# A change to a kernel

A Trainium2 kernel in Tile for eight cores. Each change is traced through the code before it is run; then its result is given, and at the end why.

## The inputs

From the reference program:

~~~python
D_MODEL = 1024
BATCH = 1
SEQ = 512
DEPTH = 2
PLE_DIM = 256
GRID_W = 64
EPS = 1e-6
ROPE_THETA = 10000.0
HA = 4
DH_A = 64
DV_A = 2 * DH_A
WIDTH_A = HA * DV_A
QBLK = 128
CB = 512
CONV_W = 31
HC = 8
DC = 64
WIDTH_C = HC * DC
NA_KR = 8
NA_KC = 16
D_FF = int(math.ceil(8 * D_MODEL / 3 / 256) * 256)
COLS = [
    HA * 2 * DH_A,
    HA * 2 * DH_A,
    WIDTH_A,
    2 * CB,
    WIDTH_C,
    WIDTH_C,
    WIDTH_C,
    3 * D_MODEL,
]
SPLITS = list(np.cumsum(COLS)[:-1].tolist())
D_IN = int(sum(COLS))
kernel_name = "hybrid_diffattn_conformer_natten_block"
_drawn_inputs = setup_float32
def setup_float32(seed: int = 0) -> dict:
    key = jax.random.key(0)
    ks = iter(jax.random.split(key, 32))
    L, D = DEPTH, D_MODEL
    def nrm(shape, scale):
        return jax.random.normal(next(ks), shape, jnp.float32) * scale
    def gain(shape):
        return 1.0 + nrm(shape, 0.02)
    return {
        "x": nrm((BATCH, SEQ, D), 1.0),
        "p": nrm((DEPTH, BATCH, SEQ, PLE_DIM), 1.0),
        "norm_mix": gain((L, D)),
        "w_in": nrm((L, D, D_IN), D ** -0.5),
        "lam_q1": nrm((L, DH_A), 0.1),
        "lam_k1": nrm((L, DH_A), 0.1),
        "lam_q2": nrm((L, DH_A), 0.1),
        "lam_k2": nrm((L, DH_A), 0.1),
        "subln_g": gain((L, DV_A)),
        "conv_w": nrm((L, CONV_W, 1, CB), CONV_W ** -0.5),
        "conv_b": nrm((L, CB), 0.02),
        "cln_g": gain((L, CB)),
        "cln_b": nrm((L, CB), 0.02),
        "rpb": nrm((L, HC, 2 * NA_KR - 1, 2 * NA_KC - 1), 0.02),
        "w_br_a": nrm((L, WIDTH_A, D), WIDTH_A ** -0.5),
        "w_br_b": nrm((L, CB, D), CB ** -0.5),
        "w_br_c": nrm((L, WIDTH_C, D), WIDTH_C ** -0.5),
        "w_o": nrm((L, D, D), D ** -0.5),
        "norm_ffn": gain((L, D)),
        "w_ffn_gate": nrm((L, D, D_FF), D ** -0.5),
        "w_ffn_up": nrm((L, D, D_FF), D ** -0.5),
        "w_ffn_down": nrm((L, D_FF, D), D_FF ** -0.5),
        "norm_ple": gain((L, D)),
        "w_ple_in": nrm((L, PLE_DIM, D), PLE_DIM ** -0.5),
        "w_ple_gate": nrm((L, D, D), D ** -0.5),
        "norm_final": gain((D,)),
    }
def setup_float32(seed=0):
    import zlib
    import numpy as np
    out = dict(_drawn_inputs(seed))
    spreads = {}
    factors = {'norm_mix': 2.743,
     'subln_g': 5.781,
     'conv_b': 3.297,
     'cln_g': 5.805,
     'cln_b': 6.187,
     'rpb': 8.0,
     'norm_ffn': 3.454,
     'norm_ple': 8.0,
     'norm_final': 2.804}
    for name, (base, spread) in spreads.items():
        noise = np.random.default_rng([zlib.crc32(name.encode()), seed]).standard_normal(out[name].shape)
        drawn = base * np.exp(spread * noise) if base else spread * noise
        out[name] = __import__('jax').numpy.asarray(drawn.astype(out[name].dtype))
    for name, factor in factors.items():
        out[name] = (out[name] * factor).astype(out[name].dtype)
    return out
def setup_inputs():
    return {k: jnp.asarray(v).astype(jnp.bfloat16) for k, v in setup_float32(0).items()}
~~~

## The kernel

This version passes the check below. Parts that the changes do not touch are left out, as marked.

~~~python
import math
import numpy as np
import ml_dtypes
import concourse.bass as bass
from concourse import mybir
L, S, D, FF = 2, 512, 1024, 2816
F = 352
EPS = 1e-6
CORES = ("core_a", "core_b", "hbm")
BF = mybir.dt.bfloat16
I32 = mybir.dt.int32
F32 = mybir.dt.float32
FR = mybir.dt.float32r
# ... lines 14 to 17 left out
HALF = 256
# ... lines 19 to 72 left out
def kernel(tc, ins, outs):
# ... lines 74 to 83 left out
    def pool(name, bufs, space=None):
        cm = tc.sbuf_pool(name=name, bufs=bufs) if space is None else (
            tc.psum_pool(name=name, bufs=bufs) if space == "psum" else
            tc.tile_pool(name=name, bufs=bufs, space=bass.MemoryType.DRAM))
        pools.append(cm)
# ... lines 89 to 92 left out
    wk = pool("wk", 2)
    ps = pool("ps", 1, "psum")
    dr = pool("dr", 1, "dram")
    def mm(name, shape=None, dt=F32):
        return ps.tile(shape or [128, 512], dt, name=name, tag="mm", bufs=5)
    def tpt(name, shape, dt=BF):
        return ps.tile(shape, dt, name=name, tag="tp", bufs=2)
    def stt(name, shape):
        return ps.tile(shape, F32, name=name, tag="st", bufs=1)
# ... lines 102 to 119 left out
    def load(out, in_):
        d = nc.sync.dma_start(out=out, in_=in_)
        loads.append(d)
# ... lines 123 to 129 left out
    win, wbra, wbc, wo, wg, wu, wd, wpi, wpg = ([None] * L for _ in range(9))
# ... lines 131 to 134 left out
    def load_win(l, names):
        w = ins["w_in"][l]
        win[l] = win[l] or {}
        for nm, c0, off, n in SEGS:
            if nm not in names:
                continue
            pk, o = PACK.get(nm, (nm, 0))
# ... lines 142 to 146 left out
            for a in range(n // 64):
                b = 8 // (n // 64)
                load(out=t[:, a * b:(a + 1) * b, o:o + n], in_=wv[:, a * b:(a + 1) * b, bass.ds(off, n)])
    MIXSEGS = ("k", "q", "a", "g", "qc", "kc", "vc", "v")
    GATESEGS = ("g0", "g1", "g2")
    def load_mid(l):
# ... lines 153 to 157 left out
        wo[l] = wts.tile([128, 8, 128], BF, name=f"wo{l}", tag=f"wo{l}")
        for a in range(2):
            load(out=wo[l][:, 4 * a:4 * a + 4], in_=ins["w_o"][l].rearrange("(k p) c -> p k c", p=128)[:, 4 * a:4 * a + 4])
    def load_ffn(l):
# ... lines 162 to 164 left out
        for a in range(4):
            for b, nm in enumerate(("w_ffn_gate", "w_ffn_up")):
                load(out=wgu[:, b, 2 * a:2 * a + 2], in_=ins[nm][l].rearrange("(k p) c -> p k c", p=128)[:, 2 * a:2 * a + 2])
# ... lines 168 to 182 left out
        load(out=wpi[l][:], in_=ins["w_ple_in"][l].rearrange("(k p) c -> p k c", p=128))
    cfr = cst.tile([128, 384], FR, name="cft")
    load_win(0, ("k",))
    load_x(2, nc.sync)
    load_x(3, nc.sync)
    load_win(0, ("a", "g"))
    identf = cfr[:, 0:128]
    rotf = cfr[:, 128:256]
    onesf = cfr[:, 256:384]
    nc.gpsimd.tensor_copy(identf, ident)
    nc.gpsimd.tensor_copy(rotf, idt[:, 128:256])
    nc.gpsimd.memset(onesf.bitcast(F32), 1.0)
    load_win(0, ("q",))
    load_win(0, ("qc", "kc"))
    tab = cst.tile([128, 2, S], F32, name="tabt")
    for a in range(2):
        nc.sync.dma_start(out=tab[:, a], in_=tab_d[:, a, :])
    cb = cst.tile([128, cb_np.shape[1] - 256], BF, name="cbt")
    nc.sync.dma_start(out=cb[:], in_=cb_d[:, 256:])
    onecol = cb[:, 0:1]
    sel2 = cb[:, 2:4]
    i2 = cb[:, 4:68]
    mask = cb[:, 68:68 + 768].rearrange("p (t r c) -> p t r c", t=3, r=8)
    nc.sync.dma_start(out=rows[8:9, :], in_=ins["norm_mix"][1:2, bass.ds(pid * 128, 128)])
    nc.sync.dma_start(out=rows[9:11, :], in_=ins["norm_ffn"][:, :])
    nc.sync.dma_start(out=rows[11:13, :], in_=ins["norm_ple"][:, :])
    nc.sync.dma_start(out=rows[13:14, :], in_=ins["norm_final"][:].rearrange("(a b) -> a b", a=1))
    nc.sync.dma_start(out=rows[14:16, :], in_=ins["subln_g"][:, :])
    nc.sync.dma_start(out=rows[16:18, 0:64], in_=ins["conv_b"][:, :])
    nc.sync.dma_start(out=rows[18:20, 0:64], in_=ins["cln_g"][:, :])
    nc.sync.dma_start(out=rows[20:22, 0:64], in_=ins["cln_b"][:, :])
    for i, nm in enumerate(("lam_q1", "lam_k1", "lam_q2", "lam_k2")):
        nc.sync.dma_start(out=rows[22 + 2 * i:24 + 2 * i, 0:64], in_=ins[nm][:, :])
    load_win(0, ("vc", "v"))
    cwr = cst.tile([16, L, 128], BF, name="cwr")
    nc.vector.memset(cwr[:], 0.0)
    for l in range(L):
        w = ins["conv_w"][l].rearrange("t a c -> (t a c)")
        g.dma_start(out=cwr[0:15, l, :], in_=w[0:1920].rearrange("(i c) -> i c", c=128))
        g.dma_start(out=cwr[15:16, l, 0:64], in_=w[1920:1984].rearrange("(i c) -> i c", c=64))
    pad = dr.tile([L, 544], BF, name="rpbpad")
    g.dma_start(out=pad[:, :], in_=zero_d[:, :])
    late = [g.dma_start(out=pad[:, 16:16 + 465], in_=ins["rpb"][:, 0].rearrange("l a b -> l (a b)"))]
# ... lines 226 to 232 stand in the diff
    load_mid(0)
    load_p(0)
    mhalf = cst.tile([128, 4], F32, name="mhalf")
    nc.vector.memset(mhalf[:], -0.5)
    def rsqrt_s(v, n, nm, tail=False, add=None, first=None):
        r = wk.tile([128, n], FR, name=f"r_{nm}", tag=f"nwr{n}", bufs=6)
        if add is not None:
            behind(nc.gpsimd.tensor_tensor(out=v, in0=v, in1=add, op=ALU.add), first)
        last = nc.gpsimd.tensor_tensor(out=r[:], in0=v, in1=mhalf[:, 0:n], op=ALU.pow)
        return (r, last) if tail else r
    order = tc.manual_schedule(engines={mybir.EngineType.PE})
    order.__enter__()
    B = {("cs", 0): rcv.tile([128, 8, 8], F32, name="r_cs")}
    for h in range(2):
        B["y", h] = rcv.tile([128, 8, 384], BF, name=f"r_y{h}")
        for st in ("m", "x2", "x4"):
            B[st, h] = rcv.tile([128, 8, HALF], BF, name=f"r_{st}{h}")
        B["x2s", h] = rcv.tile([128, 8, 2], F32, name=f"r_x2s{h}")
    CA, C1, C2_ = (0, 0, 256), (1, 0, 128), (1, 128, 128)
    for c in (CA, C1, C2_):
        h, o, n = c
        for st in ("d", "x3"):
            B[st, h, o] = rcv.tile([128, 8, n], BF, name=f"r_{st}{h}_{o}")
        for st in ("x3s", "x4s"):
            B[st, h, o] = rcv.tile([128, 8, n // 128], F32, name=f"r_{st}{h}_{o}")
    keys = list(B)
    R = {(k[0], l) + k[1:]: B[k] for l in range(L) for k in keys}
    slots = list(R) + [("x4", l, h, o) for l in range(L) for h, o, n in (CA, C1, C2_)]
    semof = {k: i for i, k in enumerate(slots)}
    def after(ins, anchor):
        tc.add_manual_dep(ins.ins, anchor.ins.name, mybir.DependencyInfo(
            mybir.DependencyClass.Sync, mybir.DependencyReason.DATA), reason="not before the data is due")
    def behind(ins, earlier):
        tc.add_manual_dep(ins.ins, earlier.ins.name, mybir.DependencyInfo(
            mybir.DependencyClass.NoSync, mybir.DependencyReason.DATA), reason="issue order")
    zp = cst.tile([128, 544], BF, name="zp")
    nc.vector.memset(zp[:], 0.0)
    def warm(n):
        t = tpt("wm", [128, 512], F32)
        for _ in range(n):
            nc.tensor.matmul(t[:], lhsT=zp[:, 0:128], rhs=zp[:, 0:512], start=True, stop=True)
    warm(6)
    vp = tpt("vp0", [128, 8])
    nc.tensor.transpose(vp[:], rows0[:], ident[0:8, 0:8])
    vec0 = cst.tile([128, 8], F32, name="vec0")
    nc.vector.tensor_copy(vec0[:], vp[:])
    ssl = cst.tile([128, 4], F32, name="ssl")
    hi = wk.tile([128, 8, S], BF, name="hi", tag="big")
    xa = wts.tile([128, 5, S], FR, name="xa", tag="wgu")
    xb = wk.tile([128, 4, S], FR, name="xb", tag="big")
    xf = [xa[:, k, :] if k < 4 else xb[:, k - 4, :] for k in range(8)]
    wf, rs0 = {}, []
    for nm, tags in (("k", ("wo1", "wbc1")), ("q", ("wpg1", "pin"))):
        wf[nm] = [(cst if tg == "pin" else wts).tile([128, 4, 128], FR, name=f"wf_{nm}{i}", tag=tg)
# ... lines 287 to 293 stand in the diff
    dve, act = [], []
    def load_half(h):
        xt[h] = [mm("xt", [128, 4, HALF], BF) for _ in range(2)]
        for ii in range(2):
            i = 2 * h + ii
            jk = wk.tile([128, D], BF, name="jk", tag="dee")
            if ii:
                dve.append(nc.vector.scalar_tensor_tensor(out=jk[:], in0=xrow[:, i, :], scalar=1.0, in1=xrow[:, i, :],
                                                          op0=ALU.mult, op1=ALU.mult, accum_out=ssl[:, i:i + 1]))
            else:
                act.append(nc.scalar.activation(jk[:], xrow[:, i, :], ACTF.Square, accum_out=ssl[:, i:i + 1]))
            for k in range(8):
                nc.tensor.transpose(xt[h][k // 4][:, k % 4, 128 * ii:128 * ii + 128], xrow[:, i, 128 * k:128 * k + 128], ident)
        hc = slice(HALF * h, HALF * h + HALF)
        dve.append(nc.vector.tensor_tensor(out=xa[:, 0:4, hc], in0=xt[h][0][:], in1=vec0[:, 0:4].unsqueeze(2).to_broadcast([128, 4, HALF]),
                                           op=ALU.mult))
        v = ssl[:, 2 * h:2 * h + 2]
        dve.append(nc.vector.tensor_scalar(out=v, in0=v, scalar1=1.0 / D, scalar2=EPS, op0=ALU.mult, op1=ALU.add))
        rs0.append(rsqrt_s(v, 2, "x0"))
        for k in range(4):
            act.append(nc.scalar.activation(xb[:, k, hc], xt[h][1][:, k, :], ACTF.Copy, scale=vec0[:, 4 + k:5 + k]))
        dve.append(nc.vector.tensor_copy(hi[:, 0:4, hc], xa[:, 0:4, hc].bitcast(F32)))
        act.append(nc.scalar.copy(hi[:, 4:8, hc], xb[:, :, hc].bitcast(F32)))
        for q in (dve, act):
            for a_, b_ in zip(q, q[1:]):
                behind(b_, a_)
            del q[:-1]
    load_half(0)
    warm(6)
    def bcast(rs, nm, n=HALF, copy=True):
        bp = stt("bp", [128, n])
        for i in range(n // 128):
            nc.tensor.matmul(bp[:, 128 * i:128 * i + 128], lhsT=rs[:, i:i + 1].to_broadcast([128, 128]),
                             rhs=identf, start=True, stop=True)
        if not copy:
            return bp
        rb = wk.tile([128, n], F32, name="rb_" + nm, tag="rb", bufs=5)
        nc.scalar.copy(rb[:], bp[:])
        return rb
    xres = cst.tile([128, S], F32, name="xres")
    def setup_res():
        xp = tpt("xp", [128, S])
        for i in range(4):
            nc.tensor.transpose(xp[:, 128 * i:128 * i + 128], xrow[:, i, bass.ds(pid * 128, 128)], ident)
        nc.scalar.copy(xres[:], xp[:])
    an = []
    for j in range(4):
# ... lines 341 to 344 left out
        an.append(t)
# ... lines 346 to 351 left out
    def setup_small():
# ... lines 353 to 355 left out
        prod = cst.tile([64, 4], FR, name="prod")
        nc.vector.tensor_tensor(out=prod[:, 0:2], in0=vec[0:64, 22:24], in1=vec[0:64, 24:26], op=ALU.mult)
        nc.vector.tensor_tensor(out=prod[:, 2:4], in0=vec[0:64, 26:28], in1=vec[0:64, 28:30], op=ALU.mult)
# ... lines 359 to 361 left out
        return prod
    def setup_lam(prod):
        lp = stt("lp", [128, 4])
        nc.tensor.matmul(lp[:], lhsT=onesf[0:64, :], rhs=prod[:], start=True, stop=True)
        le = cst.tile([128, 4], F32, name="le")
        nc.scalar.activation(le[:], lp[:], ACTF.Exp)
        nc.vector.tensor_tensor(out=nlam[:], in0=le[:, 2:4], in1=le[:, 0:2], op=ALU.subtract)
        for l in range(L):
            li = 0.8 - 0.6 * math.exp(-0.3 * l)
            nc.vector.tensor_scalar(out=nlam[:, l:l + 1], in0=nlam[:, l:l + 1], scalar1=-li, scalar2=None, op0=ALU.add)
            nc.vector.tensor_scalar(out=subg[:, l:l + 1], in0=vec[:, 14 + l:15 + l], scalar1=(1.0 - li) * math.sqrt(128.0), scalar2=None, op0=ALU.mult)
    cdiag, bm = [None] * L, [None] * L
    def setup_conv(l):
        cp = tpt("cp", [128, 16])
        nc.tensor.transpose(cp[:], cwr[:, l, :], ident[0:16, 0:16])
        cw = cst.tile([128, 16], BF, name=f"cw{l}")
        nc.vector.tensor_scalar(out=cw[:], in0=cp[:], scalar1=0.5, scalar2=None, op0=ALU.mult)
        dg = cst.tile([128, 8, 2, 64], BF, name=f"dg{l}")
        for a in range(2):
            nc.gpsimd.tensor_tensor(out=dg[:, :, a, :], in0=i2.unsqueeze(1).to_broadcast([128, 8, 64]),
                                    in1=cw[:, 8 * a:8 * a + 8].unsqueeze(2).to_broadcast([128, 8, 64]), op=ALU.mult)
        cdiag[l] = dg
    def setup_bias(l):
        bp = mm("bt", [128, 8, 48])
        for r in range(8):
            nc.tensor.matmul(bp[:], lhsT=hot[:, r, :], rhs=shf[:, l, r:r + 8, :], start=(r == 0), stop=(r == 7))
        t = cst.tile([128, 3, 8, 32], BF, name=f"bm{l}")
        for kind, o in enumerate((16, 8, 0)):
            nc.vector.tensor_tensor(out=t[:, kind], in0=bp[:, :, o:o + 32], in1=mask[:, kind], op=ALU.add)
        bm[l] = t
    pin = [None] * L
    def ple_in(l):
        pT = wk.tile([128, 2, S], BF, name="pT", tag="dee")
        for k in range(2):
            tp = mm("ptp", [128, S], BF)
            for i in range(4):
                nc.tensor.transpose(tp[:, 128 * i:128 * i + 128], prow[l][:, i, 128 * k:128 * k + 128], ident)
            nc.scalar.copy(pT[:, k, :], tp[:])
        pp = mm("pp")
        for k in range(2):
            nc.tensor.matmul(pp[:], lhsT=wpi[l][:, k, :], rhs=pT[:, k, :], start=(k == 0), stop=(k == 1))
        t = cst.tile([128, S], F32, name=f"pin{l}", tag="pin")
        nc.scalar.mul(t[:], pp[:], 0.5)
        pin[l] = t
    coll = tc.collective(replica_groups=GROUP, shared_outs=[B[k][:] for k in keys], sems=len(semof))
    cc = coll.__enter__()
    def gather(key, src, pat="R p f -> S p R f", how="repeat", dst=None):
        dst = R[key][:] if dst is None else dst
        sem = cc.sems[semof[key]]
        inc = cc.remote_dma_broadcast_einops(dst, src, remote_sem=sem, **{how: pat})
        cc.wait_inc(sem, inc, acquire=[dst])
    def hs(h):
        return slice(HALF * h, HALF * h + HALF)
# ... lines 415 to 421 stand in the diff
        return slice(HALF * c[0] + c[1], HALF * c[0] + c[1] + c[2])
    hold = []
    def dve_late(ins):
        if hold:
            behind(ins, hold[-1])
            hold.clear()
        return ins
    def send_stats(key, l, c):
        n = c[2]
        sq = wk.tile([128, n], BF, name="sq", tag="sq")
        nc.scalar.activation(sq[:], xres[:, xc(c)], ACTF.Square)
        sp = stt("sp", [128, 2])
        for i in range(n // 128):
            nc.tensor.matmul(sp[:, i:i + 1], lhsT=sq[:, 128 * i:128 * i + 128], rhs=onecol, start=True, stop=True)
        sv = wk.tile([128, 2], F32, name="sv", tag="sv")
        nc.vector.tensor_scalar(out=sv[:, 0:n // 128], in0=sp[:, 0:n // 128], scalar1=EPS / 8, scalar2=None, op0=ALU.add)
        gather((key, l, c[0]) if key == "x2s" else (key, l, c[0], c[1]), sv[:, 0:n // 128])
    def rstd_rows(keys_, anchor=None):
        w = sum(R[k].shape[2] for k in keys_)
        v = wk.tile([128, w], F32, name="vst", tag="vst")
        o = 0
        for k in keys_:
            m = R[k].shape[2]
            red = nc.vector.tensor_reduce(out=v[:, o:o + m], in_=R[k][:].rearrange("p r f -> p f r"), axis=AX.X, op=ALU.add)
            if anchor is not None:
                after(red, anchor)
            o += m
        hold.append(red)
        return rsqrt_s(v[:], w, keys_[0][0])
    class Layer:
        def __init__(self, l):
            self.l = l
            FD = FR
            self.FD = FD
            self.qk = wk.tile([64, 2, S], FR, name="qk", tag="qk", bufs=1)
            self.kr = wk.tile([128, S], FD, name=f"kr{l}", tag="kr", bufs=1)
            self.qr = wk.tile([128, 2, 128], FD, name=f"qr{l}", tag="qr", bufs=1)
            self.vv = wk.tile([128, 4, 192], BF, name="vv", tag="vv", bufs=1)
            if l == 0:
                self.hT = [hi[:, :, hs(h)] for h in range(2)]
            else:
                self.hT = [R["x4", l - 1, h] for h in range(2)]
            self.RB, self.RS = [None] * 2, [None] * 2
            self.tg, self.ys, self.kb, self.qb, self.frs, self.frw, self.zc = ([None] * 2 for _ in range(7))
            self.dd, self.nn, self.pl = {}, {}, {}
        def proj(self, nm, h, sl=None, n=HALF):
            t = mm(nm + "p", [128, n])
            o = HALF * h if self.l == 0 else 0
            cols = bass.ds(par * 128 + o, 128) if sl else slice(o, o + HALF)
            exact = self.l == 0 and nm in wf
            wt = wf[nm] if exact else win[self.l][nm]
# ... lines 473 to 478 left out
        def k(self, h):
            l = self.l
            t = self.proj("k", h)
            if l > 0:
                self.RS[h] = rstd_rows([("x4s", l - 1) + c[:2] for c in (CA, C1, C2_) if c[0] == h], self.first)
# ... lines 484 to 489 left out
        def q(self, h):
            t = self.proj("q", h, True, 128)
            self.qb[h] = qb = wk.tile([128, 128], self.FD, name=f"qb{self.l}", tag="qb")
            nc.vector.scalar_tensor_tensor(out=qb[:], in0=t[:], scalar=0.125, in1=self.RB[h][:, bass.ds(par * 128, 128)],
                                           op0=ALU.mult, op1=ALU.mult)
        def rope(self, kb, n, cosv, sinv, dst):
            rp = mm("ropeps", [128, n])
            nc.tensor.matmul(rp[:], lhsT=rotf, rhs=kb[:], start=True, stop=True)
            t1 = wk.tile([128, n], F32, name="t1", tag="f1", bufs=9)
            nc.vector.tensor_tensor(out=t1[:], in0=kb[:], in1=cosv, op=ALU.mult)
            t2 = wk.tile([128, n], F32, name="t2", tag="f1", bufs=9)
# ... lines 501 to 504 left out
        def qrot(self, h):
            o = bass.ds(par * 128 + HALF * h, 128)
            self.rope(self.qb[h], 128, tab[:, 0, o], tab[:, 1, o], self.qr[:, h, :])
        def ag(self, h):
            t = self.proj("ag", h)
            tn = wk.tile([128, HALF], F32, name="tn", tag="f1", bufs=9)
            nc.vector.tensor_tensor(out=tn[:], in0=t[:], in1=self.RB[h][:], op=ALU.mult)
            sg = wk.tile([64, HALF], F32, name="sg", tag="f1", bufs=9)
# ... lines 513 to 529 left out
        def v(self, h, i):
            t = mm("vp_", [128, 192])
            for k in range(8):
                nc.tensor.matmul(t[:], lhsT=self.hT[h][:, k, 128 * i:128 * i + 128], rhs=win[self.l]["vv"][:, k, :],
                                 start=(k == 0), stop=(k == 7))
            nc.vector.tensor_scalar(out=self.vv[:, 2 * h + i, :], in0=t[:], scalar1=self.RS[h][:, i:i + 1].bitcast(F32), scalar2=None,
                                    op0=ALU.mult)
        def gate(self, h, b):
            if b == 0:
                self.tg[h] = wk.tile([128, 3, HALF], F32, name="tg", tag="tg")
            tg = self.tg[h]
            t = self.proj(f"g{b}", h)
            dve_late(nc.vector.tensor_tensor(out=tg[:, b, :], in0=t[:], in1=self.RB[h][:], op=ALU.mult))
            nc.scalar.activation(tg[:, b, :], tg[:, b, :], ACTF.Tanh, scale=0.5)
        def conv(self):
            l = self.l
            self.z2 = z2 = wk.tile([64, S], F32, name="z2", tag="z2", bufs=1)
            self.zs = zs = wk.tile([128, S], BF, name="zs", tag="zs", bufs=1)
            zv = z2[:].rearrange("p (w r) -> p r w", r=8)
            for b in range(2):
# ... lines 550 to 554 left out
                zh = wk.tile([64, HALF], F32, name="zh", tag="f1", bufs=9)
# ... lines 556 to 560 left out
        def cstat(self):
# ... lines 562 to 564 left out
            sv = wk.tile([128, 2, 4], F32, name="csv", tag="csv", bufs=1)
            nc.vector.tensor_copy(sv[:], sp[:].rearrange("p i a -> p a i"))
            gather(("cs", self.l, 0), sv[:].rearrange("p a b -> p (a b)"))
        def crows(self):
            g = nc.gpsimd
            r = R["cs", self.l, 0]
            self.cyb = cyb = wk.tile([128, 2, 4], FR, name="cyb", tag="cyb", bufs=1)
            s4 = wk.tile([128, 4, 8], F32, name="s4", tag="s4", bufs=1)
# ... lines 573 to 576 left out
            cv = wk.tile([128, 4], F32, name="cv", tag="cv", bufs=1)
# ... lines 578 to 582 left out
        def ctail(self, h):
# ... lines 584 to 590 left out
            zc = wk.tile([64, HALF], F32, name="zc", tag="f1", bufs=9)
# ... lines 592 to 594 left out
        def ctail2(self, h):
            l, zc = self.l, self.zc[h]
            th = wk.tile([64, HALF], F32, name="th", tag="f1", bufs=9)
# ... lines 598 to 605 left out
        def nscore(self, h):
# ... lines 607 to 616 left out
            nm = wk.tile([128, 2], F32, name="nm", tag="nm")
            nc.vector.tensor_reduce(out=nm[:], in_=sp_[:], axis=AX.X, op=ALU.max, negate=True)
            sm = wk.tile([128, 2], F32, name="sm", tag="sm")
            ee = wk.tile([128, 2, 256], BF, name="ee", tag="ee")
            for jj in range(2):
                nc.scalar.activation(ee[:, jj, :], sp_[:, jj, :], ACTF.Exp, bias=nm[:, jj:jj + 1],
# ... lines 623 to 648 left out
        def dscore(self, h):
            sm = wk.tile([128, 2], F32, name="dsm", tag="dsm")
            nm = wk.tile([128, 2], F32, name="dnm", tag="dnm")
            ee = wk.tile([128, 2, 512], BF, name="dee", tag="dee")
            for c in range(2):
                sp_ = mm("dsp")
                nc.tensor.matmul(sp_[:], lhsT=self.qr[64 * c:64 * c + 64, h, :], rhs=self.kr[64 * c:64 * c + 64, :],
                                 start=True, stop=True)
                nc.vector.tensor_reduce(out=nm[:, c:c + 1], in_=sp_[:], axis=AX.X, op=ALU.max, negate=True)
                nc.scalar.activation(ee[:, c, :], sp_[:], ACTF.Exp, bias=nm[:, c:c + 1], accum_out=sm[:, c:c + 1])
            s0 = wk.tile([128, 2], F32, name="ds0", tag="ds0")
            r1 = wk.tile([128, 1], F32, name="dr1", tag="dr1")
            nc.vector.reciprocal(r1[:], sm[:, 1:2])
            nc.vector.scalar_tensor_tensor(out=r1[:], in0=r1[:], scalar=sm[:, 0:1], in1=nlam[:, self.l:self.l + 1],
                                           op0=ALU.mult, op1=ALU.mult)
            dg = wk.tile([128, 128], BF, name="ddg", tag="ddg")
            nc.vector.tensor_scalar(out=dg[:], in0=ident, scalar1=r1[:], scalar2=None, op0=ALU.mult)
            nc.vector.scalar_tensor_tensor(out=s0[:, 0:1], in0=sm[:, 0:1], scalar=128 * EPS, in1=sm[:, 0:1], op0=ALU.mult, op1=ALU.mult)
            self.dd[h] = (ee, dg, s0)
        def dT(self, h):
            ee, dg, s0 = self.dd[h]
            tp = tpt("dtp", [128, 4, 128], F32)
            for a in range(4):
                ks = slice(128 * a, 128 * a + 128)
                nc.tensor.matmul(tp[:, a, :], lhsT=ee[:, 0, ks], rhs=ident, start=True, stop=False)
                i = nc.tensor.matmul(tp[:, a, :], lhsT=ee[:, 1, ks], rhs=dg[:], start=False, stop=True)
            at = wk.tile([128, 4, 128], BF, name="dat", tag="dat")
            nc.scalar.copy(at[:], tp[:])
            self.dd[h] = (at, s0)
            return i
        def dAV(self, h):
            op = mm("dop", [128, 128])
            for a in range(4):
                i = nc.tensor.matmul(op[:], lhsT=self.dd[h][0][:, a, :], rhs=self.vv[:, a, 64:192], start=(a == 0), stop=(a == 3))
            sq = wk.tile([128, 128], BF, name="dsq", tag="dsq")
            vs = wk.tile([128, 1], F32, name="dvs", tag="dvs")
            nc.scalar.activation(sq[:], op[:], ACTF.Square, accum_out=vs[:])
            rd = rsqrt_s(vs[:], 1, "dr", add=self.dd[h][1][:, 0:1], first=self.crow)
            on = wk.tile([128, 128], BF, name="on", tag="on")
            nc.vector.tensor_scalar(out=on[:], in0=op[:], scalar1=rd[:].bitcast(F32), scalar2=None, op0=ALU.mult)
            self.dd[h] = on
            return i
        def dT2(self, h):
            tp2 = tpt("dtp2", [128, 128])
            nc.tensor.transpose(tp2[:], self.dd[h][:], ident)
# ... lines 694 to 700 stand in the diff
                nc.tensor.matmul(pa[:].rearrange("p (e q) -> p e q", e=2), lhsT=wbra[l][:, k, :],
                                 rhs=yr[:, 2 * k:2 * k + 2, 0:128], start=(k == 0), stop=(k == 3))
            pb = mm("pb", [128, HALF])
            for k in range(8):
                nc.tensor.matmul(pb[:], lhsT=wbc[l][0:64, k, :], rhs=yr[0:64, k, 128:384], start=(k == 0), stop=(k == 7))
            if mid:
                mid()
# ... lines 708 to 713 stand in the diff
                sigm(u[:], self.tg[h][:, b, :], pt[:])
                us.append(u)
                if b == 1:
                    nc.vector.tensor_tensor(out=us[0][:], in0=us[0][:], in1=us[1][:], op=ALU.add)
            ms = wk.tile([128, HALF], BF, name="ms", tag="ms")
            nc.vector.tensor_tensor(out=ms[:], in0=us[0][:], in1=us[2][:], op=ALU.add)
            gather(("m", l, h), ms[:])
        def wo(self, h):
            l = self.l
            c = (h, 0, HALF)
            xg0 = self.scaled(c, vec[:, 9 + l:10 + l])
            t = mm("wop", [128, HALF])
            for k in range(8):
                nc.tensor.matmul(t[:], lhsT=wo[l][:, k, :], rhs=R["m", l, h][:, k, :], start=(k == 0), stop=(k == 7))
            self.update("x2", c, t, hv[:, l:l + 1], xg0)
        def scaled(self, c, gvec):
            xg0 = wk.tile([128, c[2]], F32, name="xg0", tag="f1", bufs=9)
# ... lines 731 to 737 stand in the diff
                                                  op0=ALU.mult, op1=ALU.add)
        def gu(self, h, i, mid=None):
            l, hF = self.l, R["x2", self.l, h]
            n = 128 if i < 2 else 96
            if i == 0:
                self.hff = wk.tile([128, 3, HALF], BF, name="hff", tag="hff")
            p2 = mm("pgu", [128, 2, HALF])
            for b, wt in enumerate((wg[l], wu[l])):
                for k in range(8):
                    m = nc.tensor.matmul(p2[0:n, b, :], lhsT=wt[:, k, 128 * i:128 * i + n], rhs=hF[:, k, :],
                                         start=(k == 0), stop=(k == 7))
                    if i == 0 and b == 0 and k == 0:
                        rs = rstd_rows([("x2s", l, h)], m)
                if i == 0 and b == 1:
                    self.frw[h] = rs
                    self.frs[h] = bcast(rs, "x2")
            frs = self.frs[h]
            gg = wk.tile([128, HALF], F32, name="fgg", tag="f1", bufs=9)
            nc.vector.tensor_tensor(out=gg[0:n, :], in0=p2[0:n, 0, :], in1=frs[0:n, :], op=ALU.mult)
            th = wk.tile([128, HALF], F32, name="fth", tag="f1", bufs=9)
            nc.scalar.activation(th[0:n, :], gg[0:n, :], ACTF.Tanh, scale=0.5)
            ahead = mid() if mid else None
            sg = sigm(th[0:n, :], th[0:n, :], gg[0:n, :])
            if ahead:
                behind(sg, ahead)
            nc.vector.tensor_tensor(out=self.hff[0:n, i, :], in0=th[0:n, :], in1=p2[0:n, 1, :], op=ALU.mult)
        def down(self, c, q):
            l, (h, o, n) = self.l, c
            if q == 0:
                self.ds = wk.tile([128, 8, n], BF, name="dsend", tag="big")
            if n == HALF:
                pd = mm("pd", [128, 2, n])
                for e in range(2):
                    m = 2 * q + e
                    for i in range(3):
                        f = 128 if i < 2 else 96
                        nc.tensor.matmul(pd[:, e, :], lhsT=wd[l][0:f, i, 128 * m:128 * m + 128], rhs=self.hff[0:f, i, :],
                                         start=(i == 0), stop=(i == 2))
                if q % 2 == 0:
                    nc.scalar.copy(self.ds[:, 2 * q:2 * q + 2, :], pd[:])
                else:
                    dve_late(nc.vector.tensor_copy(self.ds[:, 2 * q:2 * q + 2, :], pd[:]))
                end = q == 3
            else:
# ... lines 782 to 784 left out
                    nc.tensor.matmul(pd[:], lhsT=self.hff[0:f, i, o:o + n], rhs=wd[l][0:f, i, 512 * q:512 * q + 512],
                                     start=(i == 0), stop=(i == 2))
                rs = self.frw[h][:, o // 128:o // 128 + 1].bitcast(F32)
                if q == 0:
                    nc.scalar.activation(self.ds[:, 0:4, :], pd[:], ACTF.Copy, scale=rs)
                else:
                    ev = dve_late(nc.vector.tensor_scalar(out=self.ds[:, 4:8, :], in0=pd[:], scalar1=rs, scalar2=None, op0=ALU.mult))
                end = q == 1
            if end:
                gather(("d", l, h, o), self.ds[:], "R p S f -> S p R f", "rearrange")
                if n < HALF:
                    return ev
        def x3(self, c):
            l, (h, o, n) = self.l, c
            xg0 = self.scaled(c, vec[:, 11 + l:12 + l])
            t = mm("dsum", [128, n])
            d = R["d", l, h, o]
            if n == HALF:
                for k in range(8):
                    nc.tensor.matmul(t[:], lhsT=ident, rhs=d[:, k, :], start=(k == 0), stop=(k == 7))
                dx = wk.tile([128, n], F32, name="dx", tag="f1", bufs=9)
                nc.vector.tensor_tensor(out=dx[:], in0=t[:], in1=self.frs[h][:], op=ALU.mult)
                return self.update("x3", c, dx, hv[:, 2 + l:3 + l], xg0)
            for k in range(8):
                nc.tensor.matmul(t[:], lhsT=d[:, k, :], rhs=ident, start=(k == 0), stop=(k == 7))
            return self.update("x3", c, t, hv[:, 2 + l:3 + l], xg0)
        def ple_mm(self, c):
            l, (h, o, n) = self.l, c
            pg = mm("pgp", [128, n])
            for k in range(8):
                m = nc.tensor.matmul(pg[:], lhsT=wpg[l][:, k, :], rhs=R["x3", l, h, o][:, k, :], start=(k == 0), stop=(k == 7))
                if k == 0:
                    rs = rstd_rows([("x3s", l, h, o)], m)
            self.pl[c] = pg, rs
        def ple(self, c, mid=None):
            l, (h, o, n) = self.l, c
            pg, rs = self.pl[c]
            gv = vec[:, 8:9] if l + 1 < L else gfin[:]
            xg0 = self.scaled(c, gv)
            rb = bcast(rs, "x3", n)
            th = wk.tile([128, n], F32, name="pth", tag="f1", bufs=9)
            nc.vector.tensor_tensor(out=th[:], in0=pg[:], in1=rb[:], op=ALU.mult)
            nc.scalar.activation(th[:], th[:], ACTF.Tanh, scale=0.5)
            ahead = mid() if mid else None
# ... lines 829 to 843 stand in the diff
            fo = wk.tile([128, m, 128], BF, name="fo", tag="fo")
            nc.vector.tensor_copy(fo[:], tp[:])
            send_stats("x4s", l, c)
            fr = R["x4", l, h][:].rearrange("p k f -> p (k f)")[:, 8 * o:8 * o + 8 * n].rearrange(
                "p (i k c) -> p i k c", i=m, k=8)
            gather(("x4", l, h, o), fo[:], "R p i c -> S p i R c", dst=fr)
        def final2(self, c):
            l, (h, o, n) = self.l, c
            rr = rstd_rows([("x4s", l, h, o)])
            hold.clear()
            ov = outs[0][0].rearrange("(r w) d -> w r d", w=64)
            for i in range(n // 128):
                fr = R["x4", l, h][:].rearrange("p k f -> p (k f)")[:, 8 * o + D * i:8 * o + D * i + D]
                fn = wk.tile([128, D], BF, name="fn", tag="dee")
                b = 32 * h + o // 8 + 16 * i
                if b % 32 == 0:
                    nc.vector.tensor_scalar(out=fn[:], in0=fr, scalar1=rr[:, i:i + 1].bitcast(F32), scalar2=None, op0=ALU.mult)
                else:
                    nc.vector.tensor_scalar(out=fn[:], in0=fr, scalar1=rr[:, i:i + 1].bitcast(F32), scalar2=None, op0=ALU.mult)
                (nc.sync if b % 32 == 0 else nc.scalar).dma_start(out=ov[b:b + 16], in_=fn[:])
    a = Layer(0)
    a.k(0)
    load_half(1)
    a.ag(0)
    a.q(0)
    a.qkc(0)
    a.krot(0)
    a.qrot(0)
    for l in range(L):
        a.k(1)
        if l > 0:
            gate_[0] = a.first
            load_mid(l)
            load_ffn(l)
        a.ag(1)
        a.q(1)
        a.krot(1)
        if l == 0:
            setup_conv(0)
# ... lines 883 to 890 stand in the diff
            setup_bias(0)
        else:
            a.conv()
            a.dscore(0)
            a.qrot(1)
            a.qkc(1)
        a.v(1, 0)
        a.cstat()
        a.dscore(1)
        a.nscore(0)
        a.v(1, 1)
        a.nscore(1)
        if l == 0:
            load_ffn(l)
            load_win(1, MIXSEGS)
            a.gate(0, 0)
# ... lines 907 to 912 stand in the diff
        a.dAV(0)
        a.dT(1)
# ... lines 915 to 922 stand in the diff
        a.ctail(1)
        a.nT(3)
        a.dAV(1)
        a.ctail2(1)
        a.nAV(2)
        a.nAV(3)
        if l == 0:
            a.gate(0, 2)
# ... lines 931 to 943 stand in the diff
            setup_conv(1)
        a.gu(0, 2)
        a.wo(1)
        a.down(CA, 0)
        a.down(CA, 1)
        send_stats("x2s", l, (1, 0, HALF))
        a.down(CA, 2)
        a.down(CA, 3)
        a.gu(1, 0)
        if l + 1 < L:
            a.gu(1, 1, lambda: a.x3(CA))
            a.gu(1, 2)
            send_stats("x3s", l, CA)
            ple_in(0)
            a.down(C1, 0)
            a.down(C1, 1)
            a.ple_mm(CA)
            a.down(C2_, 0)
            a.ple(CA, lambda: a.down(C2_, 1))
            setup_bias(1)
            a.x3(C1)
            send_stats("x4s", l, CA)
            ple_in(1)
            a.x3(C2_)
            send_stats("x3s", l, C1)
            b = Layer(l + 1)
            b.k(0)
            a.ple_mm(C1)
            send_stats("x3s", l, C2_)
            b.ag(0)
            a.ple_mm(C2_)
            b.krot(0)
            b.q(0)
            a.ple(C1)
            b.qrot(0)
            b.qkc(0)
            a.ple(C2_)
            b.v(0, 0)
            send_stats("x4s", l, C1)
            b.v(0, 1)
            b.gate(0, 0)
            send_stats("x4s", l, C2_)
            b.gate(0, 1)
            b.gate(0, 2)
            a = b
        else:
            a.gu(1, 1)
            a.gu(1, 2)
            a.x3(CA)
            a.down(C1, 0)
            a.down(C1, 1)
            send_stats("x3s", l, CA)
            a.down(C2_, 0)
# ... lines 997 to 1014 stand in the diff
    coll.__exit__(None, None, None)
    for cm in reversed(pools):
        cm.__exit__(None, None, None)
~~~

## The check

Each version is built for the chip and then run in the instruction-level simulator with its race detector on. The run must end, and the outputs must be finite and agree with the reference within bounds. A version can fail by a data race, a semaphore race, a deadlock, NaN or inf, wrong values, a read of memory that it has not written, or a refusal by the build. The simulator fills memory that was never written with NaN and refuses most reads of bytes that still belong to an earlier tile. Tile gives a tile its slot at its first write; tiles of one tag take their slots in the order in which the code first writes them, while other ready work may be reordered; a deadlock over slots is found when the kernel is built. The race detector takes semaphore waits and drains, with what follows from them, as order. Queue order serves between TensorE's matmuls and transposes, except in the row-tile case below; on another engine it does not order a compute instruction's write after an earlier compute instruction's read, whatever the distance. It also counts as data races, when nothing orders them, two engines on one PSUM bank and 32-partition quadrant, reads included; two matmuls from different row tiles of one tiling mode into one bank and quadrant; and two Pool instructions in which different Q7 cores both read or both write the same 16 partitions, the cores being counted from each operand's start partition. A wait on an engine's compute instruction covers its earlier compute instructions. Most reads of SBUF or PSUM bytes last written under another tensor's name are refused, padding included.

## Change 1, to the kernel above

~~~diff
--- before.py
+++ after.py
@@ -226,7 +226,7 @@
     shf = cst.tile([16, L, 15, 48], BF, name="shf")
     for l in range(L):
         pbase = pad[l, :]
-        g.dma_start(out=shf[:, l], in_=bass.AP(pbase.tensor, pbase.offset, [[1, 16], [31, 15], [1, 48]]))
+        late.append(g.dma_start(out=shf[:, l], in_=bass.AP(pbase.tensor, pbase.offset, [[1, 16], [31, 15], [1, 48]])))
     hot = cst.tile([16, 8, 128], BF, name="hot")
     late.append(g.dma_start(out=hot[:].rearrange("p a b -> p (a b)"), in_=hot_d[:, :]))
     load_win(0, GATESEGS)
@@ -287,7 +287,7 @@
                   for i, tg in enumerate(tags)]
         for i in range(2):
             cast = nc.gpsimd.tensor_copy(wf[nm][i][:], win[0][nm][:, 4 * i:4 * i + 4, :])
-        if nm == "k":
+        if nm == "q":
             for d in late:
                 behind(d, cast)
     xt = [None] * 2
@@ -415,7 +415,7 @@
     def sigm(out, t, v):
         return nc.vector.scalar_tensor_tensor(out=out, in0=t, scalar=1.0, in1=v, op0=ALU.add, op1=ALU.mult)
     def send_main(key, l, h, gvec):
-        xgb = wk.tile([128, HALF], BF, name="xgb", tag="xgb")
+        xgb = wk.tile([128, HALF], BF, name="xgb", tag="xgb", bufs=3)
         nc.vector.tensor_scalar(out=xgb[:], in0=xres[:, hs(h)], scalar1=gvec, scalar2=None, op0=ALU.mult)
         gather((key, l, h), xgb[:])
     def xc(c):
@@ -694,7 +694,7 @@
             nc.scalar.activation(self.ysend(h)[:, 0:128], tp2[:], ACTF.Copy, scale=subg[:, self.l:self.l + 1])
         def send_y(self, h):
             gather(("y", self.l, h), self.ysend(h)[:])
-        def branches(self, h, mid=None):
+        def branches(self, h, mid=None, end=None):
             l, yr = self.l, R["y", self.l, h]
             pa = mm("pa", [128, HALF])
             for k in range(4):
@@ -708,6 +708,8 @@
             pc = mm("pc", [128, HALF])
             for k in range(8):
                 nc.tensor.matmul(pc[:], lhsT=wbc[l][64:128, k, :], rhs=yr[64:128, k, 128:384], start=(k == 0), stop=(k == 7))
+            if end:
+                end()
             us = []
             for b, pt in enumerate((pa, pb, pc)):
                 u = wk.tile([128, HALF], F32, name=f"u{b}", tag="f1", bufs=9)
@@ -731,7 +733,7 @@
             nc.vector.tensor_scalar(out=xg0[:], in0=xres[:, xc(c)], scalar1=gvec, scalar2=None, op0=ALU.mult)
             return xg0
         def update(self, key, c, half, hg, xg0):
-            xgb = wk.tile([128, c[2]], BF, name="xgb", tag="xgb")
+            xgb = wk.tile([128, c[2]], BF, name="xgb", tag="xgb", bufs=3)
             nc.vector.scalar_tensor_tensor(out=xgb[:], in0=half[:], scalar=hg, in1=xg0[:], op0=ALU.mult, op1=ALU.add)
             gather((key, self.l, c[0]) if key == "x2" else (key, self.l, c[0], c[1]), xgb[:])
             return nc.vector.scalar_tensor_tensor(out=xres[:, xc(c)], in0=half[:], scalar=0.5, in1=xres[:, xc(c)],
@@ -829,15 +831,14 @@
             sg = sigm(th[:], th[:], pin[l][:, xc(c)])
             if ahead:
                 behind(sg, ahead)
-            self.xgb = xgb = wk.tile([128, n], BF, name="xgb", tag="xgb")
+            self.xgb = xgb = wk.tile([128, n], BF, name="xgb", tag="xgb", bufs=3)
             nc.vector.scalar_tensor_tensor(out=xgb[:], in0=th[:], scalar=gv, in1=xg0[:], op0=ALU.mult, op1=ALU.add)
             if l + 1 < L:
                 gather(("x4", l, h, o), xgb[:], dst=R["x4", l, h][:, :, o:o + n])
             nc.vector.tensor_tensor(out=xres[:, xc(c)], in0=xres[:, xc(c)], in1=th[:], op=ALU.add)
-        def final(self, c):
+        def final(self, c, xgb):
             l, (h, o, n) = self.l, c
             m = n // 128
-            xgb = self.xgb
             tp = mm("ftp", [128, m, 128], BF)
             for i in range(m):
                 nc.tensor.transpose(tp[:, i, :], xgb[:, 128 * i:128 * i + 128], ident)
@@ -883,8 +884,8 @@
             prod = setup_small()
             a.qkc(1)
             a.v(0, 0)
+            a.v(0, 1)
             setup_lam(prod)
-            a.v(0, 1)
             a.dscore(0)
             a.conv()
             a.qrot(1)
@@ -907,6 +908,8 @@
             setup_res()
         a.crows()
         a.dT(0)
+        if l == 0:
+            a.gate(0, 1)
         a.nT(0)
         a.nT(1)
         a.ctail(0)
@@ -915,8 +918,6 @@
         a.ctail2(0)
         a.nAV(0)
         a.nAV(1)
-        if l == 0:
-            a.gate(0, 1)
         a.nT(2)
         a.dT2(0)
         a.send_y(0)
@@ -931,13 +932,15 @@
         a.dT2(1)
         a.send_y(1)
         a.branches(0)
-        for b in range(3):
-            a.gate(1, b)
+        a.gate(1, 0)
+        a.gate(1, 1)
         if l == 0:
             load_win(1, GATESEGS)
             load_p(1)
-        a.wo(0)
-        a.branches(1, lambda: send_stats("x2s", l, CA))
+        def fill():
+            send_stats("x2s", l, CA)
+            a.gate(1, 2)
+        a.branches(1, lambda: a.wo(0), fill)
         a.gu(0, 0)
         a.gu(0, 1)
         if l == 0:
@@ -997,18 +1000,19 @@
             a.down(C2_, 1)
             a.ple_mm(CA)
             a.x3(C1)
-            a.ple(CA)
             send_stats("x3s", l, C1)
-            a.x3(C2_)
-            a.final(CA)
+            a.ple(CA, lambda: a.x3(C2_))
+            xa_ = a.xgb
             send_stats("x3s", l, C2_)
             a.ple_mm(C1)
             a.ple(C1)
+            xb_ = a.xgb
+            a.final(CA, xa_)
             a.ple_mm(C2_)
-            a.final(C1)
+            a.final(C1, xb_)
+            a.ple(C2_)
             a.final2(CA)
-            a.ple(C2_)
-            a.final(C2_)
+            a.final(C2_, a.xgb)
             a.final2(C1)
             a.final2(C2_)
     order.__exit__(None, None, None)
~~~

### Trace

1. The hunks in order.
 - Startup: the two `shf` loads join `late`, and `late` goes behind the second cast of "q" instead of "k".
 - `xgb` gets `bufs=3` at three sites (`send_main`, `update`, `ple`). `final` takes `xgb` as an argument.
 - `branches` gains `end`, called after the `pc` matmuls.
 - `a.v(0, 1)` moves before `setup_lam`.
 - Layer 0's `gate(0, 1)` moves between `dT(0)` and `nT(0)`.
 - `gate(1, 2)` moves into `fill`, after `load_win(1, GATESEGS)`. `wo(0)` becomes `mid` of `branches(1)`, and the CA `x2s` statistics move to `fill`.
 - The layer-1 tail is reordered: `x3(C2_)` sits inside `ple(CA)`, and the three finals run later.

2. Can the new `late` edges make a cycle? The loop runs "k" then "q", and `cast` is the last copy, `wf["q"][1]`, on Pool. It reads `win[0]["q"]`, loaded by `load`, which issues on `nc.sync`, and writes a slot of tag "pin". It reads neither `pad`, `shf` nor `hot`. `shf` reads `pad` after the rpb write, itself in `late`; the data dependency from that write to `shf` comes from tile accesses and not from these NoSync edges. The first printed reader of `shf` is `setup_bias(0)`, far later on TensorE. `g` is bound in an unseen line. No printed cast waits on a late DMA, so the graph stays acyclic.

3. `xgb` slots. Each is at most 256 bf16 = 512 bytes, so the pool grows by about 512 bytes; the total cannot be formed. All printed writers carry `bufs=3`. Layer-1 tail writes in code order:
 - `x3(CA)` 0, `x3(C1)` 1, `x3(C2_)` 2;
 - `ple(CA)` 0, `ple(C1)` 1, `ple(C2_)` 2.
 `ple(CA)` lives until `final(CA, xa_)`, and `ple(C1)` until `final(C1, xb_)`. `ple(C2_)` needs only the slot of `x3(C2_)`, whose reader is its gather. With two slots `ple(C2_)` would have needed CA's, but three leave no wait on later work. `x3(C2_)` inside `ple(CA)` uses a local `xgb`; `self.xgb` is set after `mid`, so `xa_` is CA's tile. `xb_` is taken directly after `ple(C1)`.

4. PSUM slots in `branches(1, ...)`. Tag "mm" has five banks. The tiles in order are `pa`, `pb`, `wop`, `pc`, `g2p`. `pa`, `pb` and `pc` are read only in the `us` loop, after `end()`. `wop` is read by both `scalar_tensor_tensor` lines of `update`, and `g2p` by the `dve_late` multiply. That is five tiles at once even if `wop` is slow, and earlier ones (`gate(1,0)`, `gate(1,1)`) are emptied by DVE without needing anything later on PE. The fifth fits exactly. The `us` sums need no further mm bank, so they can run and free the rest. `sp` uses tag "st", one bank, and its only reader is the `sv` instruction. No slot cycle.

5. Is `tg[1][:, 2, :]` written before `sigm(u[:], self.tg[h][:, b, :], pt[:])` with b = 2? `end()` stands before the loop and runs `gate(1, 2)`. `tg[1]` was made by `gate(1, 0)`, called before. The Tanh write and the sigm read are on one tile in that code order, so a RAW dependency is recorded.

6. `wo(0)` needs `R["m", l, 0]`, gathered at the end of `branches(0)`, which precedes. Its `update` reads `xres` CA and writes it, then `fill` takes statistics of the updated `xres`. The gather order remains m0, x2 0, x2s 0, m1, on every core alike. `gu(0,0)` reads x2 and x2s after both. Each key has its own `semof` index, so no two gathers share a semaphore. No core's wait precedes its own matching send in this order.

7. The load now preceding a reader: `load_win(1, GATESEGS)` is written in code before `gate(1, 2)` of layer 0 reads `win[0]["g2"]`. The tile line and its tag are left out. If the slots are shared, is the old weight overwritten? Slots are given at first write, after the release of the earlier tile, and a release depends on all its accessors, `gate(1, 2)` included. Could that wait close on itself? `gate(1, 2)` needs `hT[1]`, `RB[1]`, `win[0]["g2"]` and a bank. PE work ahead of it (`branches(1)` through `pc`, `wo(0)`) uses weights loaded earlier in code. A later sync load, such as `load_p(1)`, may stand behind the waiting one, but its reader `ple_in(1)` comes later than `gate(1, 2)` on PE. So even with a shared slot it is a delay.

8. In layer 1, `gate(1, 2)` reads `x4` of layer 0, half 1, later than before. Can another core's `x4` of layer 1 land on it? Those writes come from `final(C1)` and `final(C2_)`, behind x3, x2 and the all-core m gather of half 1. A core sends m half 1 only after its `us[2]`, which reads the tanh of `gate(1, 2)`. That chain closes it.

9. `gate(0, 1)` in layer 0, after `dT(0)`: it takes an mm bank while `dtp` is in "tp". `tg[0]` was made by `gate(0, 0)`, before it. `branches(0)` reads it much later. The bodies of `nT` and `crows` are partly left out. The gate's reader depends only on `RB[0]` and the bank, so it frees without `nT`. `v(0, 1)` before `setup_lam` fills `vv[:, 1, :]`; `lp` touches "st" only, and `nlam` is still made before `dscore(0)`.

10. Tail. `ple(CA)` opens with `xg0` and `bcast` (bank "st", copied by ACT), then `th`, then `mid`. `x3(C2_)` returns the DVE update of `xres`; `sg` is a DVE `scalar_tensor_tensor`, so `behind(sg, ahead)` joins one engine. `ahead` needs `d` for C2, sent by `down(C2_, 1)` earlier, and not `th`. No cycle. `send_stats("x3s", l, C2_)` reads `xres` C2 after x3 and before `ple(C2_)` adds to it. `send_stats("x4s", l, CA)` in `final` follows the CA add; likewise C1 and C2.

11. mm banks in the tail: `pg` CA, `dsum` C1, `dsum` C2, then `pg` C1, `ftp` CA, `pg` C2, `ftp` C1, `ftp` C2. At most `pg` plus one or two are live. `final2(CA)` follows its gathers and uses `vst`, `nwr2` and "dee" only; each earlier "dee" tile is consumed by earlier code. `final2` clears `hold`, and no later `dve_late` remains.

12. Weighing: no fault was found. The riskiest new access is layer 0's read of `win[0]["g2"]` after the layer-1 load; release by all accessors closes it, though the allocation line is unseen. Next comes the exact five-bank fit in `branches(1)`, closed by `update` and the gate's multiply each freeing their bank independently. The forecast is a pass.

Verdict before the run: it passes the check (chance of passing: 79 in 100).

### Result

The version passed the check.

## Why change 1 passed

A near version read memory that it had not written, or went out of bounds:

~~~text
concourse.bass_interp.WorkerFailure: Worker process crashed during simulation: 1 (exit code 1), 2 (exit code 1), 3 (exit code 1), 4 (exit code 1), 5 (exit code 1), 6 (exit code 1), 7 (exit code 1), 8 (exit code 1)
Worker 1 raised RuntimeError: Attempt to read data for sbuf tensor nlam_304 (id: 72) accessed memory that's uninitialized
(The other workers' errors are in this exception's `raised`, and on stderr.)
~~~

From that version to this one:

~~~diff
--- before.py
+++ after.py
@@ -886,8 +886,8 @@
             a.v(0, 0)
             a.v(0, 1)
+            setup_lam(prod)
             a.dscore(0)
             a.conv()
             a.qrot(1)
-            setup_lam(prod)
             setup_bias(0)
         else:
~~~

The place where this could most easily have broken is the reordered setup of layer 0. In the printed code `nlam` is written only by `setup_lam`: `nc.vector.tensor_tensor(out=nlam[:], in0=le[:, 2:4], in1=le[:, 0:2], op=ALU.subtract)` and the two adds after it. `dscore` reads it as `in1=nlam[:, self.l:self.l + 1]`. Tile records a read-after-write dependency only from a writer that stands earlier in the code.

The change moves `a.v(0, 1)` above `setup_lam(prod)`, which still stands before `a.dscore(0)` and now directly above it. That line keeps the result right.

The near version calls `setup_lam(prod)` after `a.qrot(1)`, so `dscore(0)` is written first and has no writer of `nlam` to wait for. Its message says so: sbuf tensor `nlam_304` "accessed memory that's uninitialized". The rule comes from the code's order and the message.

The other risks close as well. `xa_` and `xb_` keep their tiles until their `final`. `self.tg[1][:, 2, :]` is written in `fill`, which `end()` runs before the `us` loop. In `branches(1)` the tiles `pa`, `pb`, `wop`, `pc` and `g2p` make five, the count of the "mm" tag.

On a chip. No chip run of this version is shown, and a pass in the simulator leaves that open.

The trace in hindsight. Step 9 holds the deciding point: "`nlam` is still made before `dscore(0)`". It took one clause, and step 12 ranked the `g2` weights and the five-bank fit above it, although the near version fails at `nlam`.

Step 1 is false where it says that the three finals run later: only `final(CA)` moves, to after `ple(C1)`, while `final(C1)` still follows `ple_mm(C2_)` and `final(C2_)` still follows `ple(C2_)` and `final2(CA)`. The slip does not touch the verdict. Recounted: `xgb` slots 0, 1, 2, 0, 1, 2 in the tail, 512 bytes of growth, and five "mm" tiles in `branches(1)` all hold.

Step 7 rests on the left-out tile line of `load_win`, step 9 partly on the left-out bodies of `nT` and `crows`, and step 2 on the unseen binding of `g`.

The pass settles the doubts about a slot deadlock and the `late` edges for the build and the simulator only.

To carry over. When a setup call moves in a Tile kernel, list each tile that it alone writes and check that the call still stands in the code before the first method that reads the tile, since a read written earlier gets no dependency on it.
